# Trunk layer: three gated branches, output projection and gated feed-forward network

A Trainium2 kernel in Tile, and a series of changes to it. Each change is traced through the code, then its result is given.

The kernel normalises 256 tokens, transposes them into `xT`, and runs three branches, a gated merge, an output projection and a feed-forward network. Weights stream through `wraw` tiles in the order of `plan`; ScalarE and VectorE split all but the first two into `whi` and `wlo` float32r tiles, and TensorE sums three products of the halves in PSUM. `gemm` runs one 512-column chunk for both token tiles, the second delayed by `skew`; `gemm_block` runs 1,024 columns and replaces some pairs of k blocks by a seven-product scheme fed from `token_sums`. The two PSUM pools in `halves` alternate between accumulators and transposes. `pump` issues loads and splits ahead of use, `defer` places later work by a step counter, and the scheduler's dependencies and slot waits order everything else.

## The inputs

The reference program's inputs, by name, type and shape:

~~~text
x: float32 [1, 256, 2048]
ln_in_g: float32 [2048]
ln_in_b: float32 [2048]
w_in: float32 [1, 2048, 13312]
gate_bias: float32 [1, 6144]
conv_a_w: float32 [1, 3, 1024]
sg_ln_g: float32 [1, 1024]
sg_ln_b: float32 [1, 1024]
sg_w: float32 [1, 8, 128, 128]
sg_b: float32 [1, 8, 128]
cc_conv_w: float32 [1, 31, 1024]
cc_conv_b: float32 [1, 1024]
cc_ln_g: float32 [1, 1024]
cc_ln_b: float32 [1, 1024]
w_branch: float32 [1, 3, 1024, 2048]
w_out: float32 [1, 2048, 2048]
ln_mix_g: float32 [1, 2048]
ln_mix_b: float32 [1, 2048]
w_ffn_in: float32 [1, 2048, 11264]
w_ffn_out: float32 [1, 5632, 2048]
ln_ffn_g: float32 [1, 2048]
ln_ffn_b: float32 [1, 2048]
~~~

## The kernel

This version passes the check below.

~~~python
from contextlib import ExitStack
import concourse.bass as bass
import concourse.tile as tile
from concourse import bass_utils, mybir
from concourse.masks import make_identity
from concourse._compat import with_exitstack
F32 = mybir.dt.float32
F32R = mybir.dt.float32r
BF16 = mybir.dt.bfloat16
AF = mybir.ActivationFunctionType
ALU = mybir.AluOpType
P = 128
D = 2048
S = 256
NT = S // P
DA = D // 2
KC = 31
KA = 3
DFF = 5632
EPS = 1e-5
ALPHA = 2.0 ** 0.25
NW = 512
KT = 2
RAW_BUFS = 5
SPLIT_BUFS = 7
DMA_AHEAD = 6
SPLIT_AHEAD = 3
DEFER = 2
BACKGROUND = 2
WARM = 16
SKEW = 5
ACT_BLOCKS = (3, 2)
SKEW_IN = 4
DIRECT = 2
SKEW_OUT = 6
FF_PARTS = ((0, 4), (4, 8), (8, 11))
S_PAIRS = 3
H_PAIRS = 2
SUMS_AT = 5
X_PAIRS = 2
LEAD = 6
OFF_AB, OFF_AC, OFF_AH = 0, DA, 2 * DA
OFF_BU, OFF_BV = 3 * DA, 4 * DA
OFF_CA, OFF_CG = 5 * DA, 6 * DA
OFF_G = 7 * DA
@with_exitstack
def trunk_kernel(ctx: ExitStack, tc: tile.TileContext, x, ln_in_g, ln_in_b, w_in, gate_bias,
                 conv_a_w, sg_ln_g, sg_ln_b, sg_w, sg_b, cc_conv_w, cc_conv_b, cc_ln_g, cc_ln_b,
                 w_branch, w_out, ln_mix_g, ln_mix_b, w_ffn_in, w_ffn_out, ln_ffn_g, ln_ffn_b, out):
    nc = tc.nc
    PSUM = bass.MemoryType.PSUM
    const = ctx.enter_context(tc.tile_pool(name="const", bufs=1))
    wp = ctx.enter_context(tc.tile_pool(name="wp", bufs=SPLIT_BUFS))
    act = ctx.enter_context(tc.tile_pool(name="act", bufs=1))
    tmp = ctx.enter_context(tc.tile_pool(name="tmp", bufs=8))
    small = ctx.enter_context(tc.tile_pool(name="small", bufs=4))
    small.tile([P, 32], F32, name="align", bufs=1)
    halves = [ctx.enter_context(tc.tile_pool(name=f"ps_half{i}", bufs=4, space=PSUM)) for i in range(2)]
    def acc_bank():
        return halves[0].tile([P, NW], F32, name="acc")
    def tp_bank():
        return blocks(halves[1].tile([P, NW], F32, name="acc"))
    x2d = x.rearrange("b s d -> (b s) d")
    out2d = out.rearrange("b s d -> (b s) d")
    def cols(j, w=NW):
        return slice(j * w, (j + 1) * w)
    def new_tmp():
        return tmp.tile([P, NW], F32, name="tmp")
    def blocks(ap):
        return ap.rearrange("p (b d) -> p b d", d=P)
    plan = []
    chunk = {}
    def add_chunk(key, src, n0, kt0, nk):
        chunk[key] = (len(plan), nk)
        for k in range(0, nk, KT):
            r0 = (kt0 + k) * P
            plan.append(src[r0:r0 + KT * P, n0:n0 + NW].rearrange("(k p) n -> p k n", p=P))
    block = {}
    fast = set()
    def add_block(key, src, n0, kt0, nk, pairs=0):
        rest = nk - 2 * pairs
        lead = min(LEAD, rest)
        steps, k = [("one", 2 * pairs + q) for q in range(lead)], 2 * pairs + lead
        for i in range(pairs):
            steps.append(("pair", i))
            upto = 2 * pairs + lead + (rest - lead) * (i + 1) // pairs
            steps.extend(("one", q) for q in range(k, upto))
            k = upto
        steps.extend(("one", q) for q in range(k, nk))
        block[key] = []
        for kind, q in steps:
            ks = (q,) if kind == "one" else (2 * q, 2 * q + 1)
            block[key].append((kind, q, len(plan)))
            if kind == "pair":
                fast.add(len(plan))
            for kk in ks:
                r0 = (kt0 + kk) * P
                plan.append(src[r0:r0 + P, n0:n0 + 2 * NW].rearrange("p (n c) -> p n c", c=NW))
    raw_t, split_t = {}, {}
    state = {"dma": 0, "split": 0}
    background = []
    def split_tile(t, n=KT):
        hi = wp.tile([P, KT, NW], F32R, name="whi")[:, 0:n, :]
        nc.scalar.copy(out=hi, in_=t)
        lo = wp.tile([P, KT, NW], F32R, name="wlo")[:, 0:n, :]
        nc.vector.tensor_tensor(out=lo, in0=t, in1=hi.bitcast(F32), op=ALU.subtract)
        return hi, lo
    def split_pair(t0, t1):
        b12, b11, b22, b21 = t0[:, 0, :], t0[:, 1, :], t1[:, 0, :], t1[:, 1, :]
        ts = wp.tile([P, 3, NW], F32, name="tsum", bufs=1)
        def add(out, a, b):
            nc.vector.tensor_tensor(out=out, in0=a, in1=b, op=ALU.add)
        add(ts[:, 0, :], b11, b12)
        add(b12, b12, b22)
        add(ts[:, 1, :], ts[:, 0, :], b22)
        second = split_tile(t1)
        add(ts[:, 2, :], ts[:, 1, :], b21)
        low = split_tile(ts[:, 0:2, :])
        first = split_tile(t0)
        last = split_tile(ts[:, 2:3, :], 1)
        def part(pair, i):
            return pair[0][:, i, :], pair[1][:, i, :]
        return {"b11": part(first, 1), "t3": part(first, 0), "b22": part(second, 0), "b21": part(second, 1),
                "t1": part(low, 0), "t2": part(low, 1), "t4": part(last, 0)}
    def split_one():
        j = state["split"]
        if j in fast:
            split_t[j] = split_pair(raw_t.pop(j), raw_t.pop(j + 1))
            state["split"] += 2
            return
        t = raw_t.pop(j)
        split_t[j] = (t, None) if j < DIRECT else split_tile(t)
        state["split"] += 1
    def load_one():
        j = state["dma"]
        t = wp.tile([P, KT, NW], F32, name="wraw", bufs=RAW_BUFS)
        nc.sync.dma_start(out=t, in_=plan[j])
        raw_t[j] = t
        state["dma"] += 1
    def may_split():
        j = state["split"]
        return j in raw_t and (j not in fast or j + 1 in raw_t)
    def pump(i):
        while state["dma"] < min(len(plan), i + 1 + DMA_AHEAD):
            while state["dma"] - state["split"] >= RAW_BUFS:
                split_one()
            load_one()
        while state["split"] < min(len(plan), i + 1 + SPLIT_AHEAD) and may_split():
            split_one()
        for _ in range(min(BACKGROUND, len(background))):
            background.pop(0)()
    def mm_tile(ps, xh, xl, t, k, hi, lo, kk, first, last):
        ts = cols(t, P)
        if lo is None:
            nc.tensor.matmul(ps, lhsT=x_kept[t][:, k, :], rhs=hi[:, kk, :], start=first, stop=last)
            return
        nc.tensor.matmul(ps, lhsT=xh[:, k, ts], rhs=hi[:, kk, :], start=first, stop=False)
        nc.tensor.matmul(ps, lhsT=xh[:, k, ts], rhs=lo[:, kk, :], start=False, stop=False)
        nc.tensor.matmul(ps, lhsT=xl[:, k, ts], rhs=hi[:, kk, :], start=False, stop=last)
    deferred = []
    clock = [0]
    def defer(fn, after=DEFER, banks=True):
        deferred.append((clock[0] + after, fn, banks))
    def run_deferred(held=False):
        due = [d for d in deferred if d[0] <= clock[0] and not (held and d[2])]
        deferred[:] = [d for d in deferred if d not in due]
        for d in due:
            d[1]()
    def gemm(key, xs, evac, skew=0):
        first_tile, nk = chunk[key]
        xh, xl = xs
        ps = [acc_bank() for _ in range(NT)]
        n = nk // KT
        for i in range(n + skew):
            if i < n:
                pump(first_tile + i)
            for t, ii in ((0, i), (1, i - skew)):
                if not 0 <= ii < n:
                    continue
                hi, lo = split_t[first_tile + ii]
                for kk in range(KT):
                    k = ii * KT + kk
                    mm_tile(ps[t], xh, xl, t, k, hi, lo, kk, k == 0, k == nk - 1)
                if ii == n - 1:
                    if t == NT - 1:
                        halves.reverse()
                    evac(t, ps[t])
            clock[0] += 1
            run_deferred()
        for i in range(n):
            split_t.pop(first_tile + i)
    def product(ps, a, b, first, last):
        (ah, al), (bh, bl) = a, b
        nc.tensor.matmul(ps, lhsT=ah, rhs=bh, start=first, stop=False)
        nc.tensor.matmul(ps, lhsT=ah, rhs=bl, start=False, stop=False)
        nc.tensor.matmul(ps, lhsT=al, rhs=bh, start=False, stop=last)
    def gemm_block(key, xs, evac, combos=None, with_sums=None):
        steps = block[key]
        xh, xl = xs
        pairs = sum(kind == "pair" for kind, _, _ in steps)
        outs = {at: acc_bank() for at in ((0, 0), (1, 0), (0, 1), (1, 1))}
        adds, shared, free_at = {}, None, 0
        def a_of(k, t):
            return xh[:, k, cols(t, P)], xl[:, k, cols(t, P)]
        def c_of(i, c):
            return combos[0][:, c, i, :], combos[1][:, c, i, :]
        for s_, (kind, q, tile_) in enumerate(steps):
            pump(tile_)
            b = split_t.pop(tile_)
            first, last = s_ == 0, s_ == len(steps) - 1
            if kind == "one":
                hi, lo = b
                for i, ((t, n), ps) in enumerate(outs.items()):
                    product(ps, a_of(q, t), (hi[:, n, :], lo[:, n, :]), first, last)
                    if last:
                        evac(i, t, n, ps, adds.get((t, n)))
            else:
                if q == 0:
                    shared = [halves[1].tile([P, NW], F32, name="acc") for _ in range(4)]
                p1, p5, p6, p7 = shared
                st, sp = q == 0, q == pairs - 1
                product(outs[0, 1], a_of(2 * q + 1, 0), b["b21"], first, last)
                product(outs[0, 0], c_of(q, 3), b["b22"], first, last)
                product(p5, c_of(q, 0), b["t1"], st, sp)
                product(p6, c_of(q, 1), b["t2"], st, sp)
                product(p1, a_of(2 * q, 0), b["b11"], st, sp)
                product(p7, c_of(q, 2), b["t3"], st, sp)
                product(outs[1, 1], a_of(2 * q + 1, 1), b["t4"], first, last)
                if sp:
                    c1, u, r, v, w = (new_tmp() for _ in range(5))
                    nc.scalar.copy(out=c1, in_=p1)
                    nc.vector.tensor_tensor(out=u, in0=p6, in1=c1, op=ALU.add)
                    nc.vector.tensor_tensor(out=r, in0=p5, in1=u, op=ALU.subtract)
                    nc.vector.tensor_tensor(out=v, in0=u, in1=p7, op=ALU.subtract)
                    nc.vector.tensor_tensor(out=w, in0=p7, in1=r, op=ALU.add)
                    adds = {(0, 1): c1, (1, 1): v, (0, 0): r, (1, 0): w}
                    free_at = s_ + 3
                    if with_sums is not None:
                        with_sums()
            clock[0] += 1 if kind == "one" else 2
            run_deferred(shared is not None and not 0 < free_at <= s_ and not last)
        halves.reverse()
    def transpose4(src):
        tp = tp_bank()
        for b in range(4):
            nc.tensor.transpose(out=tp[:, b, :], in_=src[:, b, :], identity=ident)
        return tp
    def split_to(dst, b0, t, src):
        h = dst[0][:, b0:b0 + 4, cols(t, P)]
        nc.scalar.copy(out=h, in_=src)
        nc.vector.tensor_tensor(out=dst[1][:, b0:b0 + 4, cols(t, P)], in0=src, in1=h.bitcast(F32),
                                op=ALU.subtract)
    def mean_rstd(stats, mv=None, rs=None):
        if mv is None:
            mv = small.tile([P, 2], F32, name="mv")
        nc.vector.bn_aggr(out=mv, in_=stats)
        if rs is None:
            rs = small.tile([P, 1], F32, name="rstd")
        nc.vector.tensor_scalar(out=mv[:, 1:2], in0=mv[:, 1:2], scalar1=EPS, scalar2=None, op0=ALU.add)
        nc.gpsimd.tensor_tensor(out=rs, in0=mv[:, 1:2], in1=mhalf, op=ALU.pow)
        return mv[:, 0:1], rs
    def stats_tile(name, n):
        return [small.tile([P, n, 6], F32, name=f"{name}{t}", bufs=1) for t in range(NT)]
    wi = w_in[0]
    BR_A, BR_B, BR_C = 0, 1, 2
    def plan_in(nm, off, j):
        add_chunk((nm, j), wi, off + j * NW, 0, 16)
    def plan_branch(n):
        for b in range(2):
            add_block(("g", n, b), wi, OFF_G + n * D + 2 * b * NW, 0, 16, X_PAIRS)
            add_block(("p", n, b), w_branch[0, n], 2 * b * NW, 0, 8)
    for j in range(2):
        plan_in("cg", OFF_CG, j)
        plan_in("ca", OFF_CA, j)
    for nm, off in (("bv", OFF_BV), ("bu", OFF_BU)):
        for j in range(2):
            plan_in(nm, off, j)
    plan_branch(BR_B)
    for nm, off in (("ac", OFF_AC), ("ah", OFF_AH), ("ab", OFF_AB)):
        add_block(nm, wi, off, 0, 16, X_PAIRS)
    plan_branch(BR_A)
    plan_branch(BR_C)
    add_block(("o", 0), w_out[0], 0, 0, 16, X_PAIRS)
    for j in (2, 3):
        add_chunk(("o", j), w_out[0], j * NW, 0, 16)
    for f0, f1 in FF_PARTS:
        for f in range(f0, f1, 2):
            if f + 1 == f1:
                add_chunk(("fg", f), w_ffn_in[0], f * NW, 0, 16)
                add_chunk(("fu", f), w_ffn_in[0], DFF + f * NW, 0, 16)
                continue
            if f == 0:
                add_chunk(("fg", 0), w_ffn_in[0], 0, 0, 16)
                add_chunk(("fg", 1), w_ffn_in[0], NW, 0, 16)
            else:
                add_block(("fg", f), w_ffn_in[0], f * NW, 0, 16, S_PAIRS)
            add_block(("fu", f), w_ffn_in[0], DFF + f * NW, 0, 16, S_PAIRS)
        nk = (f1 - f0) * 4
        add_block(("fo", f0, 0), w_ffn_out[0], 0, f0 * 4, nk, H_PAIRS)
        if f1 * NW < DFF:
            add_block(("fo", f0, 1), w_ffn_out[0], 2 * NW, f0 * 4, nk, H_PAIRS)
        else:
            for j in (2, 3):
                add_chunk(("fo", f0, j), w_ffn_out[0], j * NW, f0 * 4, nk)
    cwx = ExitStack()
    cwp = cwx.enter_context(tc.tile_pool(name="cwp", bufs=1))
    cw = cwp.tile([P, 8, KC + KA], F32, name="cw")
    xin = ExitStack()
    xpool = xin.enter_context(tc.tile_pool(name="xpool", bufs=1))
    xt = [xpool.tile([P, D], F32, name=f"x{t}") for t in range(NT)]
    def load_x(t):
        for c0, c1 in ((0, 2 * NW), (2 * NW, 3 * NW), (3 * NW, 4 * NW)):
            nc.sync.dma_start(out=xt[t][:, c0:c1], in_=x2d[cols(t, P), c0:c1])
    load_x(0)
    load_one()
    load_x(1)
    for _ in range(DIRECT):
        load_one()
    ln_rows = xpool.tile([32, P], F32, name="ln_rows")
    rows = xpool.tile([64, P], F32, name="rows")
    cwrows = xpool.tile([KC + KA, DA], F32, name="cwrows")
    sgw = xpool.tile([P, 8, P], F32, name="sgw")
    for r0, src in ((0, ln_in_g), (16, ln_in_b)):
        nc.scalar.dma_start(out=ln_rows[r0:r0 + 16, :], in_=src.rearrange("(r p) -> r p", p=P))
    ident = const.tile([P, P], F32, name="ident")
    make_identity(nc, ident)
    mhalf = const.tile([P, 1], F32, name="mhalf")
    nc.vector.memset(mhalf, -0.5)
    warm = const.tile([P, 1], F32, name="warm")
    nc.scalar.activation(out=warm, in_=mhalf, func=AF.Sigmoid)
    mv_in = [const.tile([P, 2], F32, name=f"mvin{t}") for t in range(NT)]
    rs_in = [const.tile([P, 1], F32, name=f"rsin{t}") for t in range(NT)]
    prm = const.tile([P, 96], F32, name="prm")
    PR_ING, PR_INB, PR_MG, PR_MB, PR_SGB, PR_CB, PR_CLG, PR_CLB = 0, 16, 32, 48, 64, 72, 80, 88
    def pcol(base, b):
        return prm[:, base + b:base + b + 1]
    zero = xpool.tile([P, NW], BF16, name="zero")
    nc.vector.memset(zero, 0.0)
    wps = acc_bank()
    for i in range(WARM):
        nc.tensor.matmul(wps, lhsT=zero[:, 0:P], rhs=zero, start=i == 0, stop=i == WARM - 1)
    tp = tp_bank()
    nc.tensor.transpose(out=tp[:, 0, 0:32], in_=ln_rows, identity=ident[0:32, 0:32])
    nc.scalar.copy(out=prm[:, 0:32], in_=tp[:, 0, 0:32])
    def norm_transposed(dst, q, t, src, mu, rs, pg, pb, out_xhat, act=2, y=None, later=False):
        nc.vector.tensor_scalar(out=out_xhat, in0=src, scalar1=mu, scalar2=rs,
                                op0=ALU.subtract, op1=ALU.mult)
        tp = transpose4(blocks(out_xhat))
        y = blocks(new_tmp()) if y is None else y
        for b in range(4):
            g, bb = pcol(pg, 4 * q + b), pcol(pb, 4 * q + b)
            if b < act:
                nc.scalar.activation(out=y[:, b, :], in_=tp[:, b, :], func=AF.Identity, scale=g, bias=bb)
            else:
                nc.vector.tensor_scalar(out=y[:, b, :], in0=tp[:, b, :], scalar1=g, scalar2=bb,
                                        op0=ALU.mult, op1=ALU.add)
        if not later:
            split_to(dst, 4 * q, t, y)
    def new_xt(pool):
        return (pool.tile([P, 16, S], F32R, name="th"), pool.tile([P, 16, S], F32R, name="tl"))
    def token_sums(dst, q, y0, y1, n):
        a11, a12, a21, a22 = y0[:, 0:2 * n:2, :], y0[:, 1:2 * n:2, :], y1[:, 0:2 * n:2, :], y1[:, 1:2 * n:2, :]
        xa, xb = (new_tmp().rearrange("p (c b d) -> p c b d", c=2, d=P)[:, :, 0:n, :] for _ in range(2))
        x1, x2, x3, x4 = xa[:, 0], xa[:, 1], xb[:, 0], xb[:, 1]
        for o, p_, q_, op in ((x1, a21, a22, ALU.subtract), (x2, x1, a11, ALU.subtract),
                              (x3, a21, a11, ALU.subtract), (x4, a12, x2, ALU.add)):
            nc.vector.tensor_tensor(out=o, in0=p_, in1=q_, op=op)
        for c, o in ((0, xa), (2, xb)):
            h = dst[0][:, c:c + 2, q:q + n, :]
            nc.scalar.copy(out=h, in_=o)
            nc.vector.tensor_tensor(out=dst[1][:, c:c + 2, q:q + n, :], in0=o, in1=h.bitcast(F32), op=ALU.subtract)
    xT = new_xt(act)
    def new_sums():
        return tuple(act.tile([P, 4, H_PAIRS, P], F32R, name=f"sum{i}") for i in range(2))
    xTS = new_sums()
    x_kept = [blocks(xpool.tile([P, NW], F32, name=f"xk{t}")) for t in range(NT)]
    def x_stats(t):
        st = xpool.tile([P, 4, 6], F32, name=f"st{t}")
        for q in range(4):
            nc.vector.bn_stats(out=st[:, q, :], in_=xt[t][:, cols(q)])
        return mean_rstd(st, mv_in[t], rs_in[t])
    def x_norm(t, q):
        mu, rs = x_ms[t]
        norm_transposed(xT, q, t, xt[t][:, cols(q)], mu, rs, PR_ING, PR_INB, new_tmp(), act=ACT_BLOCKS[t],
                        y=x_kept[t] if q == 0 else None, later=q == 0)
    x_ms = [x_stats(0)]
    x_norm(0, 0)
    x_norm(0, 1)
    for _ in range(DIRECT + 1):
        split_one()
    x_norm(0, 2)
    x_ms.append(x_stats(1))
    for t, q in ((1, 0), (0, 3), (1, 1), (1, 2), (1, 3)):
        x_norm(t, q)
    for t in range(NT):
        split_to(xT, 0, t, x_kept[t])
    for r0, n, src in ((PR_MG, 16, ln_mix_g[0]), (PR_MB, 16, ln_mix_b[0]), (PR_CB, 8, cc_conv_b[0]),
                       (PR_CLG, 8, cc_ln_g[0]), (PR_CLB, 8, cc_ln_b[0])):
        nc.sync.dma_start(out=rows[r0 - 32:r0 - 32 + n, :], in_=src.rearrange("(r p) -> r p", p=P))
    nc.sync.dma_start(out=rows[PR_SGB - 32:PR_SGB - 24, :], in_=sg_b[0])
    nc.sync.dma_start(out=cwrows[0:KC, :], in_=cc_conv_w[0])
    nc.sync.dma_start(out=cwrows[KC:KC + KA, :], in_=conv_a_w[0])
    nc.sync.dma_start(out=sgw, in_=sg_w[0].rearrange("g t s -> t g s"))
    br = ExitStack()
    brp = None
    cc_tok, cc_stats = [], stats_tile("cst", 2)
    b_ln, wT = [], []
    def more_params():
        nonlocal brp
        tp = tp_bank()
        nc.tensor.transpose(out=tp[:, 0, 0:64], in_=rows, identity=ident[0:64, 0:64])
        nc.vector.tensor_copy(out=prm[:, 32:96], in_=tp[:, 0, 0:64])
        for b0 in range(0, 8, 2):
            tp = tp_bank()
            for b in range(2):
                nc.tensor.transpose(out=tp[:, b, 0:KC + KA], in_=cwrows[:, cols(b0 + b, P)],
                                    identity=ident[0:KC + KA, 0:KC + KA])
            nc.vector.tensor_copy(out=cw[:, b0:b0 + 2, :], in_=tp[:, 0:2, 0:KC + KA])
        nc.gpsimd.affine_select(out=sgw, in_=sgw, pattern=[[0, 8], [-1, P]], base=0, channel_multiplier=1,
                                compare_op=ALU.is_ge, fill=0.0)
        tps = [transpose4(sgw[:, b0:b0 + 4, :]) for b0 in range(0, 8, 4)]
        xin.close()
        brp = br.enter_context(tc.tile_pool(name="brp", bufs=1))
        wT.append(blocks(brp.tile([P, D], F32, name="merged0")[:, 0:DA]))
        for i, tp in enumerate(tps):
            nc.scalar.copy(out=wT[0][:, 4 * i:4 * i + 4, :], in_=tp)
        for src in (sg_ln_g, sg_ln_b):
            t_ = brp.tile([P, DA], F32, name="tok", bufs=2)
            nc.scalar.dma_start(out=t_, in_=src[0:1].broadcast_to([P, DA]))
            b_ln.append(t_)
    defer(lambda: token_sums(xTS, 0, x_kept[0], x_kept[1], X_PAIRS), SUMS_AT, False)
    defer(more_params, SUMS_AT + 1)
    def branch_c_chunk(j):
        sig, st = {}, {}
        def evac_cg(t, ps):
            sig[t] = new_tmp()
            nc.scalar.activation(out=sig[t], in_=ps, func=AF.Sigmoid)
        gemm(("cg", j), xT, evac_cg, skew=SKEW_IN if j == 0 else 0)
        def evac_ca(t, ps):
            y = new_tmp()
            nc.vector.tensor_tensor(out=y, in0=ps, in1=sig[t], op=ALU.mult)
            def later():
                if t == 0:
                    st["pad"] = brp.tile([P, 4, KC + 1 + S], F32, name="pad", bufs=2)
                    nc.vector.memset(st["pad"][:, :, 0:KC - 1], 0.0)
                tp = transpose4(blocks(y))
                nc.scalar.copy(out=st["pad"][:, :, KC - 1 + t * P:KC - 1 + (t + 1) * P], in_=tp)
                if t == NT - 1:
                    queue_conv(st["pad"])
            defer(later)
        def queue_conv(pad):
            def tap(q, b):
                if q == 0 and b == 0:
                    st["cv"] = brp.tile([P, 4, S], F32, name="cv", bufs=2)
                cv, w_ = st["cv"], cw[:, 4 * j + b, q:q + 1]
                if q == 0:
                    nc.vector.tensor_scalar(out=cv[:, b, :], in0=pad[:, b, 0:S], scalar1=w_,
                                            scalar2=pcol(PR_CB, 4 * j + b), op0=ALU.mult, op1=ALU.add)
                else:
                    nc.vector.scalar_tensor_tensor(out=cv[:, b, :], in0=pad[:, b, q:q + S], scalar=w_,
                                                   in1=cv[:, b, :], op0=ALU.mult, op1=ALU.add)
            def back():
                if not cc_tok:
                    cc_tok.extend(brp.tile([P, DA], F32, name="tok", bufs=2) for _ in range(NT))
                for t in range(NT):
                    tp = transpose4(st["cv"][:, :, cols(t, P)])
                    dst = cc_tok[t][:, cols(j)]
                    nc.scalar.copy(out=blocks(dst), in_=tp)
                    nc.vector.bn_stats(out=cc_stats[t][:, j, :], in_=dst)
            for q in range(KC):
                for b in range(4):
                    background.append(lambda q=q, b=b: tap(q, b))
            background.append(lambda: defer(back))
        gemm(("ca", j), xT, evac_ca)
    for j in range(2):
        branch_c_chunk(j)
    def finish_c(y):
        for t in range(NT):
            mu, rs = mean_rstd(cc_stats[t])
            nc.vector.tensor_scalar(out=cc_tok[t], in0=cc_tok[t], scalar1=mu, scalar2=rs,
                                    op0=ALU.subtract, op1=ALU.mult)
        for b0 in range(0, 8, 2):
            tp = tp_bank().rearrange("p (b t) d -> p b (t d)", b=2)
            for b in range(2):
                for t in range(NT):
                    nc.tensor.transpose(out=tp[:, b, cols(t, P)], in_=cc_tok[t][:, cols(b0 + b, P)],
                                        identity=ident)
            z, sg = new_tmp().rearrange("p (b s) -> p b s", b=2), new_tmp().rearrange("p (b s) -> p b s", b=2)
            for b in range(2):
                nc.vector.tensor_scalar(out=z[:, b, :], in0=tp[:, b, :], scalar1=pcol(PR_CLG, b0 + b),
                                        scalar2=pcol(PR_CLB, b0 + b), op0=ALU.mult, op1=ALU.add)
            nc.scalar.activation(out=sg, in_=z, func=AF.Sigmoid)
            nc.vector.tensor_tensor(out=z, in0=z, in1=sg, op=ALU.mult)
            h = y[0][:, b0:b0 + 2, :]
            nc.scalar.copy(out=h, in_=z)
            nc.vector.tensor_tensor(out=y[1][:, b0:b0 + 2, :], in0=z, in1=h.bitcast(F32), op=ALU.subtract)
    def new_y():
        return (brp.tile([P, 8, S], F32R, name="yh"), brp.tile([P, 8, S], F32R, name="yl"))
    vt = {(t, j): brp.tile([P, NW], F32, name="gate", bufs=4) for t in range(NT) for j in range(2)}
    bst_ = brp.tile([P, 64], F32, name="bst")
    bst = [bst_[:, 12 * t:12 * t + 12].rearrange("p (j s) -> p j s", s=6) for t in range(NT)]
    for j in range(2):
        def evac_bv(t, ps, j=j):
            nc.scalar.copy(out=vt[t, j], in_=ps)
            nc.vector.bn_stats(out=bst[t][:, j, :], in_=vt[t, j])
        gemm(("bv", j), xT, evac_bv)
    def norm_v(t, j, mu, rs):
        v = vt[t, j]
        return [lambda: nc.vector.scalar_tensor_tensor(out=v, in0=v, scalar=mu, in1=b_ln[0][:, cols(j)],
                                                       op0=ALU.subtract, op1=ALU.mult),
                lambda: nc.vector.scalar_tensor_tensor(out=v, in0=v, scalar=rs, in1=b_ln[1][:, cols(j)],
                                                       op0=ALU.mult, op1=ALU.add)]
    b_ms = [mean_rstd(bst[t]) for t in range(NT)]
    background[:0] = [f for j in range(2) for t in range(NT) for f in norm_v(t, j, *b_ms[t])]
    yb = new_y()
    for j in range(2):
        def evac_bu(t, ps, j=j):
            u = new_tmp()
            nc.scalar.copy(out=u, in_=ps)
            def later():
                mx = tp_bank()
                for b in range(4):
                    nc.tensor.matmul(mx[:, b, :], lhsT=wT[0][:, 4 * j + b, :], rhs=vt[t, j][:, cols(b, P)],
                                     start=True, stop=True)
                for b in range(4):
                    nc.vector.scalar_tensor_tensor(out=u[:, cols(b, P)], in0=mx[:, b, :],
                                                   scalar=pcol(PR_SGB, 4 * j + b), in1=u[:, cols(b, P)],
                                                   op0=ALU.add, op1=ALU.mult)
                defer(lambda: split_to(yb, 4 * j, t, transpose4(blocks(u))), 3)
            defer(later, 3 + t)
        gemm(("bu", j), xT, evac_bu)
    merged = [brp.tile([P, D], F32, name=f"merged{t}") for t in range(NT)]
    def total(ps, add):
        if add is None:
            return ps
        c = new_tmp()
        nc.vector.tensor_tensor(out=c, in0=ps, in1=add, op=ALU.add)
        return c
    def to_left(dst, sums, k, t, a, after):
        def go():
            tp = transpose4(blocks(a))
            if k > 0:
                split_to(dst, 4 * k, t, tp)
                return
            y = kept[t] = blocks(new_tmp())
            nc.scalar.copy(out=y, in_=tp)
            split_to(dst, 0, t, y)
            if t == NT - 1:
                defer(lambda: token_sums(sums, 0, kept[0], kept[1], H_PAIRS), 1, False)
        defer(go, after)
    kept = {}
    def branch(n, y, first, mT=None):
        for b in range(2):
            gates = {}
            gb = []
            def load_bias(o=n * D + 2 * b * NW):
                for i in range(2):
                    gb.append(new_tmp())
                    nc.gpsimd.dma_start(out=gb[i], in_=gate_bias[0:1, o + i * NW:o + (i + 1) * NW].broadcast_to([P, NW]))
            def evac_g(i, t, h, ps, add):
                g = gates[t, h] = brp.tile([P, NW], F32, name="gate", bufs=4)
                nc.vector.tensor_tensor(out=g, in0=total(ps, add), in1=gb[h], op=ALU.add)
                nc.scalar.activation(out=g, in_=g, func=AF.Sigmoid)
            gemm_block(("g", n, b), xT, evac_g, xTS, load_bias)
            if b == 1 and mT is not None:
                mT.extend(new_xt(act))
                mTS.extend(new_sums())
                later = late[:]
                late.clear()
                for i, f in enumerate(later):
                    f(DEFER + i)
            def evac_p(i, t, h, ps, add):
                j = 2 * b + h
                m = merged[t][:, cols(j)]
                z = gates[t, h]
                if first:
                    nc.vector.tensor_tensor(out=m, in0=ps, in1=z, op=ALU.mult)
                else:
                    nc.vector.tensor_tensor(out=z, in0=ps, in1=z, op=ALU.mult)
                    nc.vector.tensor_tensor(out=m, in0=m, in1=z, op=ALU.add)
                if mT is not None:
                    def move(after):
                        to_left(mT, mTS, j, t, m, after)
                    if b == 0:
                        late.append(move)
                    else:
                        move(DEFER + 1 + i)
            gemm_block(("p", n, b), y(), evac_p)
    late, mTS = [], []
    branch(BR_B, lambda: yb, True)
    ya = new_y()
    ac, pads, cvs = {}, {}, {}
    def evac_ac(i, t, h, ps, add):
        a = ac[t, h] = brp.tile([P, NW], F32, name="gate", bufs=4)
        if add is None:
            nc.scalar.copy(out=a, in_=ps)
        else:
            nc.vector.tensor_tensor(out=a, in0=ps, in1=add, op=ALU.add)
    gemm_block("ac", xT, evac_ac, xTS)
    def evac_ah(i, t, h, ps, add):
        u = ac[t, h]
        nc.vector.tensor_tensor(out=u, in0=total(ps, add), in1=u, op=ALU.mult)
        def later():
            if h not in pads:
                pads[h] = brp.tile([P, 4, KC + 1 + S], F32, name="pad", bufs=2)
                nc.vector.memset(pads[h][:, :, 0:KA - 1], 0.0)
            pad = pads[h]
            tp = transpose4(blocks(u))
            nc.scalar.copy(out=pad[:, :, KA - 1 + t * P:KA - 1 + (t + 1) * P], in_=tp)
            if t < NT - 1:
                return
            cv = cvs[h] = brp.tile([P, 4, S], F32, name="cv", bufs=2)
            for q in range(KA):
                for b in range(4):
                    w_ = cw[:, 4 * h + b, KC + q:KC + q + 1]
                    if q == 0:
                        nc.vector.tensor_scalar(out=cv[:, b, :], in0=pad[:, b, 0:S], scalar1=w_,
                                                scalar2=None, op0=ALU.mult)
                    else:
                        nc.vector.scalar_tensor_tensor(out=cv[:, b, :], in0=pad[:, b, q:q + S], scalar=w_,
                                                       in1=cv[:, b, :], op0=ALU.mult, op1=ALU.add)
        defer(later, DEFER + i)
    gemm_block("ah", xT, evac_ah, xTS)
    def evac_ab(i, t, h, ps, add):
        a = total(ps, add)
        if add is None:
            a = new_tmp()
            nc.scalar.copy(out=a, in_=ps)
        def later():
            tp = transpose4(blocks(a))
            z = blocks(a)
            nc.vector.tensor_tensor(out=z, in0=tp, in1=cvs[h][:, :, cols(t, P)], op=ALU.mult)
            split_to(ya, 4 * h, t, z)
        defer(later, DEFER + i)
    gemm_block("ab", xT, evac_ab, xTS)
    branch(BR_A, lambda: ya, False)
    while background:
        background.pop(0)()
    yc, mT = [], []
    def prepare_c():
        yc.extend(new_y())
        finish_c(yc)
    defer(prepare_c, 3)
    branch(BR_C, lambda: yc, False, mT)
    ffp = None
    R, x2T, xS = [], [], []
    def open_ffn():
        nonlocal ffp
        br.close()
        cwx.close()
        ffp = ctx.enter_context(tc.tile_pool(name="ffp", bufs=1))
        ffp.tile([P, 16], F32, name="align")
        x2T.extend(new_xt(ffp))
        R.extend(ffp.tile([P, D], F32, name=f"R{t}") for t in range(NT))
        xS.extend(ffp.tile([P, 4, S_PAIRS, P], F32R, name=f"xS{i}") for i in range(2))
    defer(open_ffn, 1)
    def bcast(src, j):
        t_ = new_tmp()
        nc.gpsimd.dma_start(out=t_, in_=src[0:1, cols(j)].broadcast_to([P, NW]))
        return t_
    stm = stats_tile("stm", 4)
    lg2, lb2 = (a.rearrange("(o d) -> o d", o=1) for a in (ln_in_g, ln_in_b))
    def residual_rows(j):
        for t in range(NT):
            nc.gpsimd.dma_start(out=R[t][:, cols(j)], in_=x2d[cols(t, P), cols(j)])
    def residual(j, wait):
        gj, bj = bcast(lg2, j), bcast(lb2, j)
        def go():
            for t in range(NT):
                xr = R[t][:, cols(j)]
                nc.vector.scalar_tensor_tensor(out=xr, in0=xr, scalar=mv_in[t][:, 0:1], in1=gj,
                                               op0=ALU.subtract, op1=ALU.mult)
                nc.vector.scalar_tensor_tensor(out=xr, in0=xr, scalar=rs_in[t], in1=bj,
                                               op0=ALU.mult, op1=ALU.add)
        defer(go, wait, False)
    def evac_o(t, j, ps, add=None):
        dst = R[t][:, cols(j)]
        nc.vector.scalar_tensor_tensor(out=dst, in0=dst, scalar=ALPHA, in1=total(ps, add),
                                       op0=ALU.mult, op1=ALU.add)
        nc.vector.bn_stats(out=stm[t][:, j, :], in_=dst)
        if j < 3:
            return
        mu, rs = mean_rstd(stm[t])
        for q in range(4):
            r_ = R[t][:, cols(q)]
            y = None
            if 2 * q < S_PAIRS:
                y = kept[t, q] = blocks(ffp.tile([P, NW], F32, name="a", bufs=4))
            norm_transposed(x2T, q, t, r_, mu, rs, PR_MG, PR_MB, r_, y=y)
        if t == NT - 1:
            for q in range((S_PAIRS + 1) // 2):
                defer(lambda q=q: token_sums(xS, 2 * q, kept[0, q], kept[1, q], min(2, S_PAIRS - 2 * q)), 6 + q, False)
    for j, at in enumerate((2, 4, 8, 10)):
        defer(lambda j=j: residual_rows(j), at, False)
    for j, at in enumerate((5, 7, 15, 17)):
        defer(lambda j=j: residual(j, 4), at, False)
    gemm_block(("o", 0), mT, lambda i, t, h, ps, add: evac_o(t, h, ps, add), mTS)
    for j in (2, 3):
        gemm(("o", j), mT, lambda t, ps, j=j: evac_o(t, j, ps), skew=SKEW if j == 3 else 0)
    def mix_residual(j):
        gj, bj = bcast(ln_mix_g, j), bcast(ln_mix_b, j)
        def go():
            for t in range(NT):
                cs = R[t][:, cols(j)]
                nc.vector.scalar_tensor_tensor(out=cs, in0=cs, scalar=ALPHA, in1=gj, op0=ALU.mult, op1=ALU.mult)
                nc.vector.scalar_tensor_tensor(out=cs, in0=bj, scalar=ALPHA, in1=cs, op0=ALU.mult, op1=ALU.add)
        defer(go, 3, False)
    stf = stats_tile("stm", 4)
    f_ln = {}
    def silu(ps, add=None):
        c = total(ps, add)
        a = ffp.tile([P, NW], F32, name="a", bufs=4)
        nc.scalar.activation(out=a, in_=c, func=AF.Sigmoid)
        nc.vector.tensor_tensor(out=a, in0=c, in1=a, op=ALU.mult)
        return a
    def gated(a, ps, add=None):
        nc.vector.tensor_tensor(out=a, in0=total(ps, add), in1=a, op=ALU.mult)
    def add_out(t, j, ps):
        r_ = R[t][:, cols(j)]
        nc.vector.tensor_tensor(out=r_, in0=r_, in1=ps, op=ALU.add)
        if not last_part:
            return
        nc.vector.bn_stats(out=stf[t][:, j, :], in_=r_)
        if j < 3:
            return
        mu, rs = mean_rstd(stf[t])
        for q in range(4):
            r_ = R[t][:, cols(q)]
            nc.vector.scalar_tensor_tensor(out=r_, in0=r_, scalar=mu, in1=f_ln[0, q],
                                           op0=ALU.subtract, op1=ALU.mult)
            nc.vector.scalar_tensor_tensor(out=r_, in0=r_, scalar=rs, in1=f_ln[1, q],
                                           op0=ALU.mult, op1=ALU.add)
            (nc.sync, nc.scalar)[q % 2].dma_start(out=out2d[cols(t, P), cols(q)], in_=r_)
    for f0, f1 in FF_PARTS:
        hT, hS = new_xt(act), new_sums()
        last_part = f1 * NW == DFF
        for f in range(f0, f1, 2):
            gate = {}
            if f == 0 or f + 1 == f1:
                for n in range(min(2, f1 - f)):
                    def evac_fg(t, ps, n=n):
                        gate[t, n] = silu(ps)
                    gemm(("fg", f + n), x2T, evac_fg, skew=SKEW if f + n == 0 else 0)
            else:
                def evac_fgb(i, t, n, ps, add):
                    gate[t, n] = silu(ps, add)
                gemm_block(("fg", f), x2T, evac_fgb, xS)
            if f < 4:
                for j in range(f, f + 2):
                    defer(lambda j=j: mix_residual(j), 2 + 2 * (j - f), False)
            if f + 1 == f1:
                def evac_fu(t, ps):
                    gated(gate[t, 0], ps)
                    to_left(hT, hS, f - f0, t, gate[t, 0], DEFER + t)
                gemm(("fu", f), x2T, evac_fu)
            else:
                def evac_fub(i, t, n, ps, add):
                    gated(gate[t, n], ps, add)
                    to_left(hT, hS, f + n - f0, t, gate[t, n], DEFER + 1 + i)
                gemm_block(("fu", f), x2T, evac_fub, xS)
        for b in range(2):
            if b == 1 and last_part:
                for i, src in enumerate((ln_ffn_g, ln_ffn_b)):
                    for q in range(4):
                        f_ln[i, q] = bcast(src, q)
                for j in (2, 3):
                    gemm(("fo", f0, j), hT, lambda t, ps, j=j: add_out(t, j, ps), skew=SKEW_OUT if j == 3 else 0)
            else:
                gemm_block(("fo", f0, b), hT, lambda i, t, n, ps, add, b=b: add_out(t, 2 * b + n, total(ps, add)), hS)
_INS = ["x", "ln_in_g", "ln_in_b", "w_in", "gate_bias", "conv_a_w", "sg_ln_g", "sg_ln_b", "sg_w", "sg_b",
        "cc_conv_w", "cc_conv_b", "cc_ln_g", "cc_ln_b", "w_branch", "w_out", "ln_mix_g", "ln_mix_b",
        "w_ffn_in", "w_ffn_out", "ln_ffn_g", "ln_ffn_b"]
_OUTS = [((1, 256, 2048), "float32")]
def kernel(**inputs):
    import numpy as _np
    import concourse.bacc as _bacc
    import concourse.tile as _tile
    from concourse import mybir as _mybir
    from concourse.bass_utils import run_bass_kernel_spmd as _run
    nc = _bacc.Bacc("TRN2", target_bir_lowering=False, num_devices=1)
    arrays, args = {}, []
    for name in _INS:
        a = _np.ascontiguousarray(inputs[name])
        arrays[f"in_{name}_dram"] = a
        args.append(nc.dram_tensor(f"in_{name}_dram", a.shape, _mybir.dt.from_np(a.dtype), kind="ExternalInput").ap())
    for i, (shape, dtype) in enumerate(_OUTS):
        dt = _mybir.dt.from_np(_np.dtype(dtype))
        args.append(nc.dram_tensor(f"out_{i}_dram", shape, dt, kind="ExternalOutput").ap())
    with _tile.TileContext(nc) as tc:
        trunk_kernel(tc, *args)
    r = _run(nc, [arrays], core_ids=[0])
    got = tuple(r.results[0][f"out_{i}_dram"] for i in range(len(_OUTS)))
    return got[0]
~~~

## The check

Each version is built for the chip and then run in the instruction-level simulator with its race detector on. The run must end, and the outputs must be finite and agree with the reference within bounds. A version can fail by a data race (a PSUM bank conflict among them), a semaphore race, a deadlock, NaN or inf, wrong values, a read of memory that it has not written, or a refusal by the build. The simulator fills memory that was never written with NaN and refuses most reads of bytes that still belong to an earlier tile. Tile gives a tile its slot at its first write; tiles of one tag take their slots in the order in which the code first writes them, while other ready work may be reordered; a deadlock over slots is found when the kernel is built.

## Change 1, to the kernel above

~~~diff
--- before.py
+++ after.py
@@ -31,7 +31,6 @@
 SKEW = 5
 ACT_BLOCKS = (3, 2)
 SKEW_IN = 4
-DIRECT = 2
 SKEW_OUT = 6
 FF_PARTS = ((0, 4), (4, 8), (8, 11))
 S_PAIRS = 3
@@ -129,7 +128,7 @@
             state["split"] += 2
             return
         t = raw_t.pop(j)
-        split_t[j] = (t, None) if j < DIRECT else split_tile(t)
+        split_t[j] = split_tile(t)
         state["split"] += 1
     def load_one():
         j = state["dma"]
@@ -151,9 +150,6 @@
             background.pop(0)()
     def mm_tile(ps, xh, xl, t, k, hi, lo, kk, first, last):
         ts = cols(t, P)
-        if lo is None:
-            nc.tensor.matmul(ps, lhsT=x_kept[t][:, k, :], rhs=hi[:, kk, :], start=first, stop=last)
-            return
         nc.tensor.matmul(ps, lhsT=xh[:, k, ts], rhs=hi[:, kk, :], start=first, stop=False)
         nc.tensor.matmul(ps, lhsT=xh[:, k, ts], rhs=lo[:, kk, :], start=False, stop=False)
         nc.tensor.matmul(ps, lhsT=xl[:, k, ts], rhs=hi[:, kk, :], start=False, stop=last)
@@ -314,8 +310,7 @@
     load_x(0)
     load_one()
     load_x(1)
-    for _ in range(DIRECT):
-        load_one()
+    load_one()
     ln_rows = xpool.tile([32, P], F32, name="ln_rows")
     rows = xpool.tile([64, P], F32, name="rows")
     cwrows = xpool.tile([KC + KA, DA], F32, name="cwrows")
@@ -342,7 +337,7 @@
     tp = tp_bank()
     nc.tensor.transpose(out=tp[:, 0, 0:32], in_=ln_rows, identity=ident[0:32, 0:32])
     nc.scalar.copy(out=prm[:, 0:32], in_=tp[:, 0, 0:32])
-    def norm_transposed(dst, q, t, src, mu, rs, pg, pb, out_xhat, act=2, y=None, later=False):
+    def norm_transposed(dst, q, t, src, mu, rs, pg, pb, out_xhat, act=2, y=None):
         nc.vector.tensor_scalar(out=out_xhat, in0=src, scalar1=mu, scalar2=rs,
                                 op0=ALU.subtract, op1=ALU.mult)
         tp = transpose4(blocks(out_xhat))
@@ -354,8 +349,7 @@
             else:
                 nc.vector.tensor_scalar(out=y[:, b, :], in0=tp[:, b, :], scalar1=g, scalar2=bb,
                                         op0=ALU.mult, op1=ALU.add)
-        if not later:
-            split_to(dst, 4 * q, t, y)
+        split_to(dst, 4 * q, t, y)
     def new_xt(pool):
         return (pool.tile([P, 16, S], F32R, name="th"), pool.tile([P, 16, S], F32R, name="tl"))
     def token_sums(dst, q, y0, y1, n):
@@ -382,18 +376,16 @@
     def x_norm(t, q):
         mu, rs = x_ms[t]
         norm_transposed(xT, q, t, xt[t][:, cols(q)], mu, rs, PR_ING, PR_INB, new_tmp(), act=ACT_BLOCKS[t],
-                        y=x_kept[t] if q == 0 else None, later=q == 0)
+                        y=x_kept[t] if q == 0 else None)
     x_ms = [x_stats(0)]
     x_norm(0, 0)
+    split_one()
     x_norm(0, 1)
-    for _ in range(DIRECT + 1):
-        split_one()
+    split_one()
     x_norm(0, 2)
     x_ms.append(x_stats(1))
     for t, q in ((1, 0), (0, 3), (1, 1), (1, 2), (1, 3)):
         x_norm(t, q)
-    for t in range(NT):
-        split_to(xT, 0, t, x_kept[t])
     for r0, n, src in ((PR_MG, 16, ln_mix_g[0]), (PR_MB, 16, ln_mix_b[0]), (PR_CB, 8, cc_conv_b[0]),
                        (PR_CLG, 8, cc_ln_g[0]), (PR_CLB, 8, cc_ln_b[0])):
         nc.sync.dma_start(out=rows[r0 - 32:r0 - 32 + n, :], in_=src.rearrange("(r p) -> r p", p=P))
~~~

The change drops the `DIRECT` path, so the first two weight tiles go through `split_tile`, `x_norm` splits quarter 0 at once, and the prologue calls `load_one` and `split_one` twice each. Two things are to be checked: whether each early `split_one` finds its tile in `raw_t`, and whether the seven `whi` and `wlo` slots suffice for the first `cg` chunk under `SKEW_IN`.

`load_one` is called once after `load_x(0)` and once after `load_x(1)`, so `raw_t` holds entries 0 and 1 of `plan`. Both belong to chunk `("cg", 0)`, which `add_chunk` keeps out of `fast`. The `split_one` after `x_norm(0, 0)` pops entry 0 and the one after `x_norm(0, 1)` pops entry 1, so each finds its tile.

The chunk has eight tiles. Step `i` runs `t` 0 on tile `i` and `t` 1 on tile `i - 4`, after `pump` has split through tile `i + 3`. Tile 7, split at step 4, takes the slot of tile 0, whose last reader is `t` 1 in that same step.

That matmul needs tile 0 and blocks 0 and 1 of `xT`, which `split_to` inside `x_norm(1, 0)` has written. The `t` 0 matmul ahead of it needs tile 4, split at step 1. Neither needs tile 7, so the slot comes free. Each later tile `i + 3` waits in the same way for tile `i - 4`, and no circle closes.

Verdict: it passes the check.

Result: the version passed the check.

## Change 2, to the kernel above

~~~diff
--- before.py
+++ after.py
@@ -392,8 +392,6 @@
     x_ms.append(x_stats(1))
     for t, q in ((1, 0), (0, 3), (1, 1), (1, 2), (1, 3)):
         x_norm(t, q)
-    for t in range(NT):
-        split_to(xT, 0, t, x_kept[t])
     for r0, n, src in ((PR_MG, 16, ln_mix_g[0]), (PR_MB, 16, ln_mix_b[0]), (PR_CB, 8, cc_conv_b[0]),
                        (PR_CLG, 8, cc_ln_g[0]), (PR_CLB, 8, cc_ln_b[0])):
         nc.sync.dma_start(out=rows[r0 - 32:r0 - 32 + n, :], in_=src.rearrange("(r p) -> r p", p=P))
~~~

The change removes the loop that called `split_to(xT, 0, t, x_kept[t])` after the `x_norm` calls, and leaves `later=q == 0` and the `DIRECT` path in place. Two things are to be checked: whether the `DIRECT` tiles cover only matmuls that take `x_kept` in place of `xT`, and whether blocks 0 to 3 of `xT` are written before any gemm reads them.

`split_one` stores `(t, None)` only for `j < DIRECT`, entries 0 and 1 of `plan`. These are the first two tiles of chunk `("cg", 0)`, with `k` 0 to 3. For them `mm_tile` takes `lhsT=x_kept[t][:, k, :]`, and the other six tiles of the chunk use `k` 4 to 15. The direct path thus covers blocks 0 to 3 for this one chunk only.

`x_norm` passes `later=q == 0`, so `norm_transposed` skips `split_to(dst, 4 * q, t, y)` for quarter 0. The calls with `q` 1, 2 and 3 write blocks 4 to 15 of `xT`.

The next chunk, `("ca", 0)`, starts at entry 8 of `plan`. Entry 8 is not below `DIRECT`, so `split_tile` gives it a `lo` tile and `mm_tile` goes past its early return. At step 0, with `t` 0 and `k` 0, the first matmul takes `lhsT=xh[:, k, ts]`, which is block 0 of the `th` tile. Those bytes were never written, and every accumulation of this chunk includes them.

Verdict: it reads memory that it has not written, or goes out of bounds.

Result: the version read memory that it had not written, or went out of bounds.

~~~text
RuntimeError: Attempt to read data for sbuf tensor th_140 (id: 25) accessed memory that's uninitialized
~~~

## Change 3, on top of change 1

~~~diff
--- before.py
+++ after.py
@@ -22,7 +22,7 @@
 NW = 512
 KT = 2
 RAW_BUFS = 5
-SPLIT_BUFS = 7
+SPLIT_BUFS = 6
 DMA_AHEAD = 6
 SPLIT_AHEAD = 3
 DEFER = 2
@@ -36,8 +36,9 @@
 S_PAIRS = 3
 H_PAIRS = 2
 SUMS_AT = 5
-X_PAIRS = 2
+X_PAIRS = 4
 LEAD = 6
+LEAD_G = 4
 OFF_AB, OFF_AC, OFF_AH = 0, DA, 2 * DA
 OFF_BU, OFF_BV = 3 * DA, 4 * DA
 OFF_CA, OFF_CG = 5 * DA, 6 * DA
@@ -76,9 +77,9 @@
             plan.append(src[r0:r0 + KT * P, n0:n0 + NW].rearrange("(k p) n -> p k n", p=P))
     block = {}
     fast = set()
-    def add_block(key, src, n0, kt0, nk, pairs=0):
+    def add_block(key, src, n0, kt0, nk, pairs=0, lead=LEAD):
         rest = nk - 2 * pairs
-        lead = min(LEAD, rest)
+        lead = min(lead, rest)
         steps, k = [("one", 2 * pairs + q) for q in range(lead)], 2 * pairs + lead
         for i in range(pairs):
             steps.append(("pair", i))
@@ -98,29 +99,32 @@
     raw_t, split_t = {}, {}
     state = {"dma": 0, "split": 0}
     background = []
-    def split_tile(t, n=KT):
-        hi = wp.tile([P, KT, NW], F32R, name="whi")[:, 0:n, :]
+    def split_tile(t):
+        hi = wp.tile([P, KT, NW], F32R, name="whi")
         nc.scalar.copy(out=hi, in_=t)
-        lo = wp.tile([P, KT, NW], F32R, name="wlo")[:, 0:n, :]
+        lo = wp.tile([P, KT, NW], F32R, name="wlo")
         nc.vector.tensor_tensor(out=lo, in0=t, in1=hi.bitcast(F32), op=ALU.subtract)
         return hi, lo
     def split_pair(t0, t1):
         b12, b11, b22, b21 = t0[:, 0, :], t0[:, 1, :], t1[:, 0, :], t1[:, 1, :]
-        ts = wp.tile([P, 3, NW], F32, name="tsum", bufs=1)
+        ts = wp.tile([P, NW], F32, name="tsum", bufs=1)
         def add(out, a, b):
             nc.vector.tensor_tensor(out=out, in0=a, in1=b, op=ALU.add)
-        add(ts[:, 0, :], b11, b12)
+        add(ts, b11, b12)
         add(b12, b12, b22)
-        add(ts[:, 1, :], ts[:, 0, :], b22)
         second = split_tile(t1)
-        add(ts[:, 2, :], ts[:, 1, :], b21)
-        low = split_tile(ts[:, 0:2, :])
         first = split_tile(t0)
-        last = split_tile(ts[:, 2:3, :], 1)
+        add(b22, ts, b22)
+        add(b21, b22, b21)
+        low = split_tile(t1)
+        hi = wp.tile([P, NW], F32R, name="thi", bufs=1)
+        nc.scalar.copy(out=hi, in_=ts)
+        lo = wp.tile([P, NW], F32R, name="tlo", bufs=1)
+        nc.vector.tensor_tensor(out=lo, in0=ts, in1=hi.bitcast(F32), op=ALU.subtract)
         def part(pair, i):
             return pair[0][:, i, :], pair[1][:, i, :]
         return {"b11": part(first, 1), "t3": part(first, 0), "b22": part(second, 0), "b21": part(second, 1),
-                "t1": part(low, 0), "t2": part(low, 1), "t4": part(last, 0)}
+                "t1": (hi, lo), "t2": part(low, 0), "t4": part(low, 1)}
     def split_one():
         j = state["split"]
         if j in fast:
@@ -217,11 +221,11 @@
                 st, sp = q == 0, q == pairs - 1
                 product(outs[0, 1], a_of(2 * q + 1, 0), b["b21"], first, last)
                 product(outs[0, 0], c_of(q, 3), b["b22"], first, last)
-                product(p5, c_of(q, 0), b["t1"], st, sp)
-                product(p6, c_of(q, 1), b["t2"], st, sp)
                 product(p1, a_of(2 * q, 0), b["b11"], st, sp)
                 product(p7, c_of(q, 2), b["t3"], st, sp)
+                product(p6, c_of(q, 1), b["t2"], st, sp)
                 product(outs[1, 1], a_of(2 * q + 1, 1), b["t4"], first, last)
+                product(p5, c_of(q, 0), b["t1"], st, sp)
                 if sp:
                     c1, u, r, v, w = (new_tmp() for _ in range(5))
                     nc.scalar.copy(out=c1, in_=p1)
@@ -263,7 +267,7 @@
         add_chunk((nm, j), wi, off + j * NW, 0, 16)
     def plan_branch(n):
         for b in range(2):
-            add_block(("g", n, b), wi, OFF_G + n * D + 2 * b * NW, 0, 16, X_PAIRS)
+            add_block(("g", n, b), wi, OFF_G + n * D + 2 * b * NW, 0, 16, X_PAIRS, LEAD_G if b else LEAD)
             add_block(("p", n, b), w_branch[0, n], 2 * b * NW, 0, 8)
     for j in range(2):
         plan_in("cg", OFF_CG, j)
@@ -273,7 +277,7 @@
             plan_in(nm, off, j)
     plan_branch(BR_B)
     for nm, off in (("ac", OFF_AC), ("ah", OFF_AH), ("ab", OFF_AB)):
-        add_block(nm, wi, off, 0, 16, X_PAIRS)
+        add_block(nm, wi, off, 0, 16, X_PAIRS, LEAD if nm == "ab" else LEAD_G)
     plan_branch(BR_A)
     plan_branch(BR_C)
     add_block(("o", 0), w_out[0], 0, 0, 16, X_PAIRS)
@@ -365,9 +369,9 @@
             nc.vector.tensor_tensor(out=dst[1][:, c:c + 2, q:q + n, :], in0=o, in1=h.bitcast(F32), op=ALU.subtract)
     xT = new_xt(act)
     def new_sums():
-        return tuple(act.tile([P, 4, H_PAIRS, P], F32R, name=f"sum{i}") for i in range(2))
+        return tuple(act.tile([P, 4, X_PAIRS, P], F32R, name=f"sum{i}") for i in range(2))
     xTS = new_sums()
-    x_kept = [blocks(xpool.tile([P, NW], F32, name=f"xk{t}")) for t in range(NT)]
+    x_kept = [[blocks(xpool.tile([P, NW], F32, name=f"xk{t}{q}")) for q in range(2)] for t in range(NT)]
     def x_stats(t):
         st = xpool.tile([P, 4, 6], F32, name=f"st{t}")
         for q in range(4):
@@ -376,7 +380,7 @@
     def x_norm(t, q):
         mu, rs = x_ms[t]
         norm_transposed(xT, q, t, xt[t][:, cols(q)], mu, rs, PR_ING, PR_INB, new_tmp(), act=ACT_BLOCKS[t],
-                        y=x_kept[t] if q == 0 else None)
+                        y=x_kept[t][q] if q < 2 else None)
     x_ms = [x_stats(0)]
     x_norm(0, 0)
     split_one()
@@ -420,8 +424,9 @@
             t_ = brp.tile([P, DA], F32, name="tok", bufs=2)
             nc.scalar.dma_start(out=t_, in_=src[0:1].broadcast_to([P, DA]))
             b_ln.append(t_)
-    defer(lambda: token_sums(xTS, 0, x_kept[0], x_kept[1], X_PAIRS), SUMS_AT, False)
-    defer(more_params, SUMS_AT + 1)
+    for q in range(2):
+        defer(lambda q=q: token_sums(xTS, 2 * q, x_kept[0][q], x_kept[1][q], 2), SUMS_AT + q, False)
+    defer(more_params, SUMS_AT + 2)
     def branch_c_chunk(j):
         sig, st = {}, {}
         def evac_cg(t, ps):
~~~

The change raises `X_PAIRS` to 4, cuts `SPLIT_BUFS` to 6, builds some of `split_pair`'s sums in place, and keeps two quarters of `x_kept` for `token_sums`. Two things are to be checked: whether six `whi` and `wlo` slots let the `SKEW_OUT` gemm proceed, and whether `mTS` is written for every pair that block `("o", 0)` reads.

The gemm with `SKEW_OUT` has `nk` 12, six tiles, and they end `plan`. `t` 0 runs over all six, then `t` 1 does. Six slots hold six tiles, and their former tenants, the six tiles of `j` 2, were read without skew.

`to_left` calls `token_sums(sums, 0, kept[0], kept[1], H_PAIRS)`, which fills pairs 0 and 1 of `mTS`. Block `("o", 0)`, planned with `X_PAIRS` 4, also reads pairs 2 and 3. That is a fault, but pair 2 is the tenth step of the block.

The first step already fails. With four pairs, `steps` opens at `2 * pairs`, `k` 8. `evac_p` queues the `t` 0 `move` for blocks 8 to 11 of `mT` with `DEFER + 1`, three ticks. One tick ends the last step of `("p", 2, 1)`, and two end the first two steps of `("o", 0)`. The first product therefore reads `xh[:, 8, 0:128]` before its write. `act` has one `th` slot, so those bytes still belong to `xT`; a chip would multiply by them.

Verdict: it reads memory that it has not written, or goes out of bounds.

Result: the version read memory that it had not written, or went out of bounds.

~~~text
RuntimeError: Attempt to read data for sbuf tensor th_6173 (id: 1157) accessed memory that's potentially conflicting with
  - th_138 (line 358, id: 24)
~~~

## Change 4, on top of change 1

~~~diff
--- before.py
+++ after.py
@@ -22,7 +22,7 @@
 NW = 512
 KT = 2
 RAW_BUFS = 5
-SPLIT_BUFS = 7
+SPLIT_BUFS = 6
 DMA_AHEAD = 6
 SPLIT_AHEAD = 3
 DEFER = 2
@@ -36,8 +36,9 @@
 S_PAIRS = 3
 H_PAIRS = 2
 SUMS_AT = 5
-X_PAIRS = 2
+X_PAIRS = 4
 LEAD = 6
+LEAD_G = 4
 OFF_AB, OFF_AC, OFF_AH = 0, DA, 2 * DA
 OFF_BU, OFF_BV = 3 * DA, 4 * DA
 OFF_CA, OFF_CG = 5 * DA, 6 * DA
@@ -76,9 +77,9 @@
             plan.append(src[r0:r0 + KT * P, n0:n0 + NW].rearrange("(k p) n -> p k n", p=P))
     block = {}
     fast = set()
-    def add_block(key, src, n0, kt0, nk, pairs=0):
+    def add_block(key, src, n0, kt0, nk, pairs=0, lead=LEAD):
         rest = nk - 2 * pairs
-        lead = min(LEAD, rest)
+        lead = min(lead, rest)
         steps, k = [("one", 2 * pairs + q) for q in range(lead)], 2 * pairs + lead
         for i in range(pairs):
             steps.append(("pair", i))
@@ -98,29 +99,32 @@
     raw_t, split_t = {}, {}
     state = {"dma": 0, "split": 0}
     background = []
-    def split_tile(t, n=KT):
-        hi = wp.tile([P, KT, NW], F32R, name="whi")[:, 0:n, :]
+    def split_tile(t):
+        hi = wp.tile([P, KT, NW], F32R, name="whi")
         nc.scalar.copy(out=hi, in_=t)
-        lo = wp.tile([P, KT, NW], F32R, name="wlo")[:, 0:n, :]
+        lo = wp.tile([P, KT, NW], F32R, name="wlo")
         nc.vector.tensor_tensor(out=lo, in0=t, in1=hi.bitcast(F32), op=ALU.subtract)
         return hi, lo
     def split_pair(t0, t1):
         b12, b11, b22, b21 = t0[:, 0, :], t0[:, 1, :], t1[:, 0, :], t1[:, 1, :]
-        ts = wp.tile([P, 3, NW], F32, name="tsum", bufs=1)
+        ts = wp.tile([P, NW], F32, name="tsum", bufs=1)
         def add(out, a, b):
             nc.vector.tensor_tensor(out=out, in0=a, in1=b, op=ALU.add)
-        add(ts[:, 0, :], b11, b12)
+        add(ts, b11, b12)
         add(b12, b12, b22)
-        add(ts[:, 1, :], ts[:, 0, :], b22)
         second = split_tile(t1)
-        add(ts[:, 2, :], ts[:, 1, :], b21)
-        low = split_tile(ts[:, 0:2, :])
         first = split_tile(t0)
-        last = split_tile(ts[:, 2:3, :], 1)
+        add(b22, ts, b22)
+        add(b21, b22, b21)
+        low = split_tile(t1)
+        hi = wp.tile([P, NW], F32R, name="thi", bufs=1)
+        nc.scalar.copy(out=hi, in_=ts)
+        lo = wp.tile([P, NW], F32R, name="tlo", bufs=1)
+        nc.vector.tensor_tensor(out=lo, in0=ts, in1=hi.bitcast(F32), op=ALU.subtract)
         def part(pair, i):
             return pair[0][:, i, :], pair[1][:, i, :]
         return {"b11": part(first, 1), "t3": part(first, 0), "b22": part(second, 0), "b21": part(second, 1),
-                "t1": part(low, 0), "t2": part(low, 1), "t4": part(last, 0)}
+                "t1": (hi, lo), "t2": part(low, 0), "t4": part(low, 1)}
     def split_one():
         j = state["split"]
         if j in fast:
@@ -217,11 +221,11 @@
                 st, sp = q == 0, q == pairs - 1
                 product(outs[0, 1], a_of(2 * q + 1, 0), b["b21"], first, last)
                 product(outs[0, 0], c_of(q, 3), b["b22"], first, last)
-                product(p5, c_of(q, 0), b["t1"], st, sp)
-                product(p6, c_of(q, 1), b["t2"], st, sp)
                 product(p1, a_of(2 * q, 0), b["b11"], st, sp)
                 product(p7, c_of(q, 2), b["t3"], st, sp)
+                product(p6, c_of(q, 1), b["t2"], st, sp)
                 product(outs[1, 1], a_of(2 * q + 1, 1), b["t4"], first, last)
+                product(p5, c_of(q, 0), b["t1"], st, sp)
                 if sp:
                     c1, u, r, v, w = (new_tmp() for _ in range(5))
                     nc.scalar.copy(out=c1, in_=p1)
@@ -263,7 +267,7 @@
         add_chunk((nm, j), wi, off + j * NW, 0, 16)
     def plan_branch(n):
         for b in range(2):
-            add_block(("g", n, b), wi, OFF_G + n * D + 2 * b * NW, 0, 16, X_PAIRS)
+            add_block(("g", n, b), wi, OFF_G + n * D + 2 * b * NW, 0, 16, X_PAIRS, LEAD_G if b else LEAD)
             add_block(("p", n, b), w_branch[0, n], 2 * b * NW, 0, 8)
     for j in range(2):
         plan_in("cg", OFF_CG, j)
@@ -273,10 +277,10 @@
             plan_in(nm, off, j)
     plan_branch(BR_B)
     for nm, off in (("ac", OFF_AC), ("ah", OFF_AH), ("ab", OFF_AB)):
-        add_block(nm, wi, off, 0, 16, X_PAIRS)
+        add_block(nm, wi, off, 0, 16, X_PAIRS, LEAD if nm == "ab" else LEAD_G)
     plan_branch(BR_A)
     plan_branch(BR_C)
-    add_block(("o", 0), w_out[0], 0, 0, 16, X_PAIRS)
+    add_block(("o", 0), w_out[0], 0, 0, 16, H_PAIRS)
     for j in (2, 3):
         add_chunk(("o", j), w_out[0], j * NW, 0, 16)
     for f0, f1 in FF_PARTS:
@@ -365,9 +369,9 @@
             nc.vector.tensor_tensor(out=dst[1][:, c:c + 2, q:q + n, :], in0=o, in1=h.bitcast(F32), op=ALU.subtract)
     xT = new_xt(act)
     def new_sums():
-        return tuple(act.tile([P, 4, H_PAIRS, P], F32R, name=f"sum{i}") for i in range(2))
+        return tuple(act.tile([P, 4, X_PAIRS, P], F32R, name=f"sum{i}") for i in range(2))
     xTS = new_sums()
-    x_kept = [blocks(xpool.tile([P, NW], F32, name=f"xk{t}")) for t in range(NT)]
+    x_kept = [[blocks(xpool.tile([P, NW], F32, name=f"xk{t}{q}")) for q in range(2)] for t in range(NT)]
     def x_stats(t):
         st = xpool.tile([P, 4, 6], F32, name=f"st{t}")
         for q in range(4):
@@ -376,7 +380,7 @@
     def x_norm(t, q):
         mu, rs = x_ms[t]
         norm_transposed(xT, q, t, xt[t][:, cols(q)], mu, rs, PR_ING, PR_INB, new_tmp(), act=ACT_BLOCKS[t],
-                        y=x_kept[t] if q == 0 else None)
+                        y=x_kept[t][q] if q < 2 else None)
     x_ms = [x_stats(0)]
     x_norm(0, 0)
     split_one()
@@ -420,8 +424,9 @@
             t_ = brp.tile([P, DA], F32, name="tok", bufs=2)
             nc.scalar.dma_start(out=t_, in_=src[0:1].broadcast_to([P, DA]))
             b_ln.append(t_)
-    defer(lambda: token_sums(xTS, 0, x_kept[0], x_kept[1], X_PAIRS), SUMS_AT, False)
-    defer(more_params, SUMS_AT + 1)
+    for q in range(2):
+        defer(lambda q=q: token_sums(xTS, 2 * q, x_kept[0][q], x_kept[1][q], 2), SUMS_AT + q, False)
+    defer(more_params, SUMS_AT + 2)
     def branch_c_chunk(j):
         sig, st = {}, {}
         def evac_cg(t, ps):
~~~

The change raises `X_PAIRS` to 4 but plans block `("o", 0)` with `H_PAIRS`, cuts `SPLIT_BUFS` to 6, and builds some of `split_pair`'s sums in place. Two things are to be checked: whether each block reads only slices of `sum0` and `sum1` that `token_sums` wrote, and whether six `whi` and `wlo` slots let the `SKEW_OUT` gemm proceed without a deadlock.

`token_sums` runs on `xTS` at ticks 5 and 6, with `q` 0 and 2 and `n` 2, and `more_params` closes `xpool` at tick 7. Pairs 0 to 3 are thus written before the `g`, `ac`, `ah` and `ab` blocks read them. `to_left` writes pairs 0 and 1 of `mTS` and `hS`, and `("o", 0)` and the `fo` blocks, planned with `H_PAIRS` 2, read those two. The in-place `add(b22, ts, b22)` follows `second = split_tile(t1)`, so `second` holds the old values.

The gemm with `SKEW_OUT` 6 has six tiles, the last of `plan`. Tile `s` takes the slot of tile `s` of `j` 2, which both token tiles read without skew. With `SKEW` 5, tile `s` takes the slot of tile `s - 6`, freed by `t` 1 at step `s - 1`, before `t` 0 needs tile `s`. A pair writes three `whi` tiles, so each of them takes the slot of a tile that an earlier step reads. No circle forms.

`wp` gives up 8,192 bytes per partition, exactly what the wider `sum0` and `sum1` add. `tsum`, `thi` and `tlo` total the former 6,144.

Verdict: it passes the check.

Result: the version passed the check.

## Change 5, on top of change 1

~~~diff
--- before.py
+++ after.py
@@ -21,14 +21,15 @@
 ALPHA = 2.0 ** 0.25
 NW = 512
 KT = 2
-RAW_BUFS = 5
+RAW_BUFS = 4
 SPLIT_BUFS = 7
-DMA_AHEAD = 6
+DMA_AHEAD = 5
 SPLIT_AHEAD = 3
 DEFER = 2
 BACKGROUND = 2
 WARM = 16
 SKEW = 5
+POOL_SPLIT = (0,)
 ACT_BLOCKS = (3, 2)
 SKEW_IN = 4
 SKEW_OUT = 6
@@ -576,7 +577,7 @@
                     if b == 0:
                         late.append(move)
                     else:
-                        move(DEFER + 1 + i)
+                        move(DEFER + i)
             gemm_block(("p", n, b), y(), evac_p)
     late, mTS = [], []
     branch(BR_B, lambda: yb, True)
@@ -594,7 +595,7 @@
         nc.vector.tensor_tensor(out=u, in0=total(ps, add), in1=u, op=ALU.mult)
         def later():
             if h not in pads:
-                pads[h] = brp.tile([P, 4, KC + 1 + S], F32, name="pad", bufs=2)
+                pads[h] = brp.tile([P, 4, KC - 1 + S], F32, name="pad", bufs=2)
                 nc.vector.memset(pads[h][:, :, 0:KA - 1], 0.0)
             pad = pads[h]
             tp = transpose4(blocks(u))
~~~

The change lowers `RAW_BUFS` to 4 and `DMA_AHEAD` to 5, issues the second-half `move` calls one step earlier, narrows branch A's `pad`, and adds an unused `POOL_SPLIT`. Two things are to be checked: whether `pump` always has both raw tiles of a pair loaded when `split_pair` takes them, and whether the earlier `to_left` transposes find free banks and finished `merged` columns.

`pump(i)` loads until `dma` is `i + 6`, and only while `dma - split` is below 4. A forced `split_one` therefore finds at least four loaded entries, `j + 1` among them. The second loop splits while `split` is below `i + 4`; its largest `j` is `i + 3`, and `j + 1` is `i + 4`, below `dma`. Both tiles of a pair are always loaded. Each load after the first four comes with the split of entry `dma - 4` already issued, so a slot comes free.

`evac_p` issues `nc.vector.tensor_tensor(out=m, in0=m, in1=z, op=ALU.add)` before `move(DEFER + i)`, so the transposes of those `merged` columns depend on the finished add. The four `go` calls run after steps 0 to 3 of `("o", 0)`. They take the four banks of the `("p", 2, 1)` outputs, each released by its `in0=ps` read, already issued. `shared` asks for banks only at step 6, and block 8 of `mT` is first read at step 4.

Branch A writes and reads `KA - 1 + S`, 258 of the 286 columns of `pad`.

Verdict: it passes the check.

Result: the version passed the check.

## Change 6, on top of change 4

~~~diff
--- before.py
+++ after.py
@@ -22,7 +22,7 @@
 NW = 512
 KT = 2
 RAW_BUFS = 5
-SPLIT_BUFS = 6
+SPLIT_BUFS = 7
 DMA_AHEAD = 6
 SPLIT_AHEAD = 3
 DEFER = 2
~~~

The change raises `SPLIT_BUFS` from 6 to 7, which adds one slot each to `whi` and `wlo` in `wp`. Two things are to be checked: whether the larger `wp` fits in SBUF beside `act` with its wider `sum0` and `sum1`, `tmp`, and `brp` or `ffp`, and whether seven slots hold the split tiles that the `SKEW_OUT` gemm keeps live.

In `wp`, `whi` and `wlo` now take 57,344 bytes per partition, `wraw` 20,480, and `tsum`, `thi` and `tlo` 6,144: 83,968. `act` holds 32,768 for `th` and `tl` and 16,384 for `sum0` and `sum1`. `tmp` adds 16,384, and `const`, `small` and `cwp` add 1,088, 704 and 1,088. The sum is 152,384.

`more_params` closes `xpool` and opens `brp` while `cwp` is still open. `brp` needs 16,384 for `merged0` and `merged1`, 8,192 for `tok`, 9,216 for `pad`, 8,192 for `cv`, 16,384 for `yh` and `yl`, 8,192 for `gate` and 256 for `bst`: 66,816. Together that is 219,200 bytes. The Trainium skill's page "SBUF — State Buffer" puts usable space at about 208 KiB, 212,992 bytes, so `brp` cannot be placed.

The `SKEW_OUT` gemm has six tiles, which seven slots hold, so the second place is sound. `ffp`, 69,696 bytes, overflows as well, but `open_ffn` opens it only after `brp` has closed, so `brp` is met first.

Verdict: the build refuses it.

Result: the version was refused by the build.

~~~text
ValueError: Not enough space for pool "brp" with 65.25 kb per partition, max_allocated=0 in MemoryType.SB. There was 59.03125 kb per partition left
  Pool allocated at kernel.py:419
  line 787, in kernel: trunk_kernel(tc, *args)
~~~
